# A change to a kernel

A Trainium2 kernel in raw Bass. Each change is traced through the code before it is run; then its result is given, and at the end why.

## The inputs

From the reference program:

~~~python
D_MODEL = 1024
BATCH = 1
SEQ = 1024
DEPTH = 2
DEC_BATCH = 8
DEC_SEQ = 1
PAST_LEN = 8192
PAGE_SIZE = 128
N_EVEN = (DEPTH + 1) // 2
N_ODD = DEPTH // 2
HG_H = 4
HG_DK = 128
HG_DV = D_MODEL // 2 // HG_H
NSA_H = 8
NSA_DH = D_MODEL // 2 // NSA_H
NSA_KV = 2
NSA_R = NSA_H // NSA_KV
NSA_BLK = 64
NSA_TOPK = 16
NSA_WINDOW = 512
NSA_CMP_HID = NSA_DH
NSA_QB = 128
NSA_Q = NSA_H * NSA_DH
GLA_H = 4
GLA_DK = D_MODEL // 2 // GLA_H
GLA_DV = D_MODEL // GLA_H
GLA_RANK = 16
GLA_TAU = 16.0
CHUNK = 32
D_FF = ((-(-8 * D_MODEL // 3) + 255) // 256) * 256
EPS = 1e-6
NEG = -1e30
TINY = 1e-30
HG_W = 2 * HG_H * HG_DK + 2 * HG_H * HG_DV
NSA_W = NSA_Q + 6 * NSA_KV * NSA_DH + 3 * NSA_H
EVEN_W = HG_W + NSA_W
EVEN_OUT = HG_H * HG_DV + NSA_H * NSA_DH
ODD_W = 2 * GLA_H * GLA_DK + 2 * GLA_H * GLA_DV + GLA_RANK
ODD_OUT = GLA_H * GLA_DV
kernel_name = 'hybrid_hgrn2_nsa_gla_decoder_step'
~~~

The reference program's inputs, by name, type and shape:

~~~text
x_prompt: float32 [1, 1024, 1024]
x_sample: float32 [8, 1, 1024]
cache_nsa_kv: float32 [1, 640, 128, 4, 2, 64]
cache_win_kv: float32 [1, 8, 512, 2, 2, 64]
state_hgrn: float32 [1, 8, 4, 128, 128]
state_gla: float32 [1, 8, 4, 128, 256]
page_table: int32 [8, 64]
w_in_even: float32 [1, 1024, 3352]
hg_lb_logits: float32 [2, 512]
hg_norm: float32 [1, 128]
nsa_cmp_pos: float32 [1, 2, 64, 64]
nsa_cmp_w1: float32 [1, 2, 4096, 64]
nsa_cmp_w2: float32 [1, 2, 64, 64]
w_out_even: float32 [1, 1024, 1024]
w_in_odd: float32 [1, 1024, 3088]
gla_wa2: float32 [1, 16, 512]
gla_ba: float32 [1, 512]
gla_norm: float32 [1, 256]
w_out_odd: float32 [1, 1024, 1024]
norm_mix: float32 [2, 1024]
norm_ffn: float32 [2, 1024]
norm_final: float32 [1024]
ffn_w13: float32 [2, 1024, 5632]
ffn_w2: float32 [2, 2816, 1024]
~~~

## The kernel

This version passes the check below. Parts that the changes do not touch are left out, as marked.

~~~python
from contextlib import ExitStack, contextmanager
import numpy as np
import concourse.bass as bass
from concourse import mybir
F32 = mybir.dt.float32
I32 = mybir.dt.int32
ALU = mybir.AluOpType
ACT = mybir.ActivationFunctionType
AX_X = mybir.AxisListType.X
ds = bass.ds
P = 128
DM = 1024
KT = DM // P
SEQ = 1024
NB = 8
# ... lines 16 to 18 left out
QT = SEQ // P
# ... lines 20 to 34 left out
HEADS = 4
# ... lines 36 to 40 left out
class Tally:
    def __init__(self, sem):
        self.sem, self.n, self.reg, self.start, self.per = sem, 0, None, 0, 0
# ... lines 44 to 53 left out
    def chain(self, eng, ins):
        self.up(ins)
# ... lines 56 to 61 stand in the diff
    def sem(name):
# ... lines 63 to 69 stand in the diff
    n = int(np.prod(shape))
# ... lines 71 to 75 left out
def alloc(nc, ctx, m):
    def sb(name, shape, dt=F32):
        return ctx.enter_context(nc.sbuf_tensor(name, shape, dt))
# ... lines 79 to 85 left out
    m.LB = sb("LB", [P, 2, HEADS])
# ... lines 87 to 90 left out
    m.PS = ctx.enter_context(nc.psum_tensor("PS", [P, 8, 512], F32))
# ... lines 92 to 94 left out
    m.w_in = [ctx.enter_context(nc.semaphore(f"w_in{i}")) for i in range(2)]
    m.acc_ready = [ctx.enter_context(nc.semaphore(f"acc_ready{i}")) for i in range(3)]
    m.acc_free = [ctx.enter_context(nc.semaphore(f"acc_free{i}")) for i in range(3)]
    m.pool = Tally(ctx.enter_context(nc.semaphore("pool_step")))
    m.act = Tally(ctx.enter_context(nc.semaphore("act_step")))
    m.dve = Tally(ctx.enter_context(nc.semaphore("dve_step")))
    m.t = 2
def load_tile(sp, m, off, src, kt, i=0, per=0):
    t = m.t + off
    sp.wait_ge(m.acc_ready[2], i * per + t - 1)
    sp.dma_start(m.WR[:, t % 2, 0:kt * P], src).then_inc(m.w_in[t % 2], 16)
# ... lines 106 to 119 left out
def setup(nc, m, d):
    with nc.semaphore("x_in") as x_in, nc.Block() as block:
# ... lines 122 to 165 left out
    with (nc.semaphore("sq_ready") as sq_ready, nc.semaphore("sq_added") as sq_added,
          nc.semaphore("ss_ready") as ss_ready, nc.semaphore("std_ready") as std_ready, nc.Block() as block):
# ... lines 168 to 289 left out
def lower_bounds(nc, m, d):
# ... lines 291 to 293 left out
    with nc.semaphore("logits_in") as logits_in, nc.semaphore("exp_ready") as exp_ready, nc.Block() as block:
# ... lines 295 to 307 left out
        after = t.n - 4
# ... lines 309 to 331 left out
def linear_attention(nc, m, d, gla):
    V = GV if gla else P
    VT = V // P
# ... lines 335 to 337 left out
    states_in, states_out, state_p = (d["gla_in"], d["gla_s"], d["gla_p"]) if gla else (d["hg_in"], d["hg_s"], d["hg_p"])
# ... lines 339 to 344 left out
    qT, kT, fT = take(TOK), take(TOK), None if gla else take(TOK)
    vT, gT = take(VT, TOK), take(VT, TOK)
# ... lines 347 to 356 left out
    GN = take(VT)
# ... lines 358 to 361 left out
    NBG = 1024 // V
    NG = NB // NBG
    S0 = X0[:, 0:1024].rearrange("p (b v) -> p b v", b=NBG)
    WA = X0[0:RANK + 1, 1024:1024 + HEADS * P]
# ... lines 366 to 371 left out
    CF = m.cum[:].rearrange("p a b -> p (a b)")
# ... lines 373 to 379 stand in the diff
        fs_ready = sem("fs_ready")
        wah_ready = sem("wah_ready")
        z_ready = sem("z_ready")
        ls_step = sem("ls_step")
        ln_step = sem("ln_step")
        nat_ready = sem("nat_ready")
        nat_read = sem("nat_read")
        smp_turned = sem("smp_turned")
        smp_step = sem("smp_step")
        sums_ready = sem("sums_ready")
        ex_ready = sem("ex_ready")
        qs_ready = sem("qs_ready")
        ks_ready = sem("ks_ready")
        a_ready = sem("a_ready")
        am_ready = sem("am_ready")
        as_ready = sem("as_ready")
        kt_ready = sem("kt_ready")
        kn_ready = sem("kn_ready")
        u_ready = sem("u_ready")
        s_ready = sem("s_ready")
        o_ready = sem("o_ready")
        o_read = sem("o_read")
        st_in = sem("st_in")
        st_out = sem("st_out")
        outer_ready = sem("outer_ready")
        st_ready = sem("st_ready")
        st_used = sem("st_used")
        sq_ready = sem("sq_ready")
        on_step = sem("on_step")
# ... lines 409 to 415 stand in the diff
                sp.dma_start(WA, d["wa2"]).then_inc(small_in, 16)
            sp.dma_start(GN, d["gla_gain"] if gla else d["hg_gain"]).then_inc(small_in, 16)
# ... lines 418 to 434 stand in the diff
        @block.tensor
        def _(pe):
            def turn(out, in_):
# ... lines 438 to 485 stand in the diff
                for c in range(QT):
                    if c + 1 < QT:
# ... lines 488 to 523 stand in the diff
                        else:
                            mm = turn(m.PS[:, 6 + n % 2, 0:P], ON[:, QT, v * P:(v + 1) * P])
                        mm.then_inc(turn_ready, 1)
        @block.scalar
        def _(act):
            def evac(off, dst, func, scale=1.0):
                for c, cols in CHUNKS:
# ... lines 531 to 578 stand in the diff
                    if c + 1 < QT:
# ... lines 580 to 605 stand in the diff
            def bc(x, *shape):
# ... lines 607 to 644 stand in the diff
                queries(0)
# ... lines 646 to 679 stand in the diff
                                                 in0=m.PS[:, 6 + n % 2:7 + n % 2, 0:t1 - t0], scalar=GN[:, v:v + 1],
                                                 in1=gT[:, v:v + 1, t0:t1], op0=ALU.mult, op1=ALU.mult)\
                           .then_inc(turn_read, 1)
    m.t += HEADS * NTL
# ... lines 684 to 717 left out
def prepare_attention(nc, m, d):
    NT = m.NT
    with (nc.semaphore("w_cmp_in") as w_cmp_in, nc.semaphore("z_ready") as z_ready,
          nc.semaphore("h_sum") as h_sum, nc.semaphore("h_ready") as h_ready,
          nc.semaphore("c_sum") as c_sum, nc.semaphore("c_read") as c_read,
          nc.semaphore("rows_out") as rows_out, nc.semaphore("v_turned") as v_turned, nc.semaphore("g_turned") as g_turned, nc.Block() as block):
# ... lines 724 to 774 left out
        def _(pe):
# ... lines 776 to 789 left out
            pe.wait_ge(h_ready, 2)
# ... lines 791 to 797 left out
            mm.then_inc(c_sum, 1)
# ... lines 799 to 801 left out
            mm.then_inc(c_sum, 1)
        @block.scalar
        def _(act):
            for kv in range(2):
                act.wait_ge(h_sum, kv + 1)
                act.activation(m.HC[:, kv], m.PS[0:DH, kv, 0:G * PBLK], ACT.Silu).then_inc(h_ready, 1)
# ... lines 808 to 811 left out
def attention(nc, m, d):
    assert PBLK <= TOPK
    NT, SS, PT, VN = m.NT, m.SS, m.PT, m.VN
    STEPS = [(g, kind, i) for g in range(G) for kind in range(2) for i in range(QT)]
    NS = len(STEPS)
    first_key = [0 if kind == 0 else max(0, i - WIN // P) for g, kind, i in STEPS]
    ntile = [i + 1 - f for (g, kind, i), f in zip(STEPS, first_key)]
    ngroup = [-(-n // 4) for n in ntile]
    before = np.cumsum([0] + ngroup).tolist()
    NGR = before[-1]
# ... lines 822 to 828 stand in the diff
        cp_step = sem("cp_step")
        cexp_ready = sem("cexp_ready")
        cpt_ready = sem("cpt_ready")
        cpt_read = sem("cpt_read")
        co_ready = sem("co_ready")
        co_read = sem("co_read")
        qk_ready = sem("qk_ready")
        s_ready = sem("s_ready")
        p_ready = sem("p_ready")
        pt_ready = sem("pt_ready")
        pt_read = sem("pt_read")
        pv_ready = sem("pv_ready")
        gr_ready = sem("gr_ready")
        coef_ready = sem("coef_ready")
        o_added = sem("o_added")
# ... lines 844 to 850 stand in the diff
                def scores(s):
# ... lines 852 to 890 stand in the diff
                        mm = pe.transpose(m.PS[0:DH, 4 + b, i % 4 * P:(i % 4 + 1) * P],
# ... lines 892 to 902 stand in the diff
                    turn_probs(s)
# ... lines 904 to 910 stand in the diff
                    mm.then_inc(ot_ready, 1)
        @block.scalar
# ... lines 913 to 931 stand in the diff
                for s in range(NS):
                    if s + 1 < NS:
# ... lines 934 to 947 stand in the diff
        def _(dve):
# ... lines 949 to 954 left out
            def cbc(x):
# ... lines 956 to 963 stand in the diff
                    bias = m.AS[:, g, SEQ - n:SEQ] if kind == 0 else m.AW[:, g, WIN + P - n:WIN + P]
                    dve.tensor_tensor_reduce(SS[:, s % 2, 0:n], sbank(s)[:, 0:n], bias, -1.0, 3e38, ALU.add, ALU.min,
# ... lines 966 to 1006 stand in the diff
                       .then_inc(co_read, 1)
# ... lines 1008 to 1024 stand in the diff
                score(0)
                score_waits(1)
                dve.tensor_copy(m.GR2, m.GR[:, :, 1:3]).then_inc(gr_ready, 1)
                score(1)
                for s in range(NS):
                    g, kind, i = STEPS[s]
# ... lines 1031 to 1038 stand in the diff
                        add(s - 1)
                add(NS - 1)
# ... lines 1041 to 1043 left out
def sample_memory(m):
# ... lines 1045 to 1095 left out
    m.OT = carve(W, 4356, (ROWS,), 0, DH)
# ... lines 1097 to 1103 stand in the diff
        gx_ready = sem("gx_ready")
# ... lines 1105 to 1107 left out
        pt_ready = sem("pt_ready")
        block = ctx.enter_context(nc.Block())
# ... lines 1110 to 1162 left out
        def _(dve):
# ... lines 1164 to 1207 left out
                                           v_new, ALU.mult))
# ... lines 1209 to 1215 stand in the diff
        h_sum = sem("h_sum")
# ... lines 1217 to 1241 stand in the diff
                                   start=(j == 0), stop=(j == 31))
# ... lines 1243 to 1257 stand in the diff
                        mm = pe.matmul(m.PS[u * DH:(u + 1) * DH, 5, g * DH:(g + 1) * DH], m.HS[:, u, 1, g],
                                       m.W2C[:, 1], start=True, stop=True)
# ... lines 1260 to 1281 stand in the diff
                                    m.PS[u * DH:(u + 1) * DH, 5, 0:P].rearrange("p (a b) -> p a b", b=DH))\
                       .then_inc(c_read, 1)
# ... lines 1284 to 1290 stand in the diff
        imp_sum, imp_ready = sem("imp_sum"), sem("imp_ready")
# ... lines 1292 to 1299 left out
        pt_ready, pt_read = sem("pt_ready"), sem("pt_read")
        pg_ready = sem("pg_ready")
        o_ready, ot_ready, place_ready = sem("o_ready"), sem("ot_ready"), sem("place_ready")
        block = ctx.enter_context(nc.Block())
# ... lines 1304 to 1316 left out
        def _(pe):
# ... lines 1318 to 1320 left out
            mm.then_inc(cs_ready, 1)
# ... lines 1322 to 1467 left out
        linear_attention(nc, m, d, gla=False)
# ... lines 1469 to 1473 left out
        linear_attention(nc, m, d, gla=True)
# ... lines 1475 to 1587 left out
~~~

## The check

Each version is built for the chip and then run in the instruction-level simulator with its race detector on. The run must end, and the outputs must be finite and agree with the reference within bounds. A version can fail by a data race, a semaphore race, a deadlock, NaN or inf, wrong values, a read of memory that it has not written, or a refusal by the build. The simulator fills memory that was never written with NaN and refuses most reads of bytes that still belong to an earlier tile. The race detector takes semaphore waits and drains, with what follows from them, as order. Queue order serves between TensorE's matmuls and transposes, except in the row-tile case below; on another engine it does not order a compute instruction's write after an earlier compute instruction's read, whatever the distance. It also counts as data races, when nothing orders them, two engines on one PSUM bank and 32-partition quadrant, reads included; two matmuls from different row tiles of one tiling mode into one bank and quadrant; and two Pool instructions in which different Q7 cores both read or both write the same 16 partitions, the cores being counted from each operand's start partition. A wait on an engine's compute instruction covers its earlier compute instructions. Most reads of SBUF or PSUM bytes last written under another tensor's name are refused, padding included.

## Change 1, to the kernel above

~~~diff
--- before.py
+++ after.py
@@ -56,6 +56,14 @@
         eng.wait_ge(self.sem, self.now())
 class Memory:
     pass
+ONE = 1
+@contextmanager
+def started(nc, sems):
+    for sem in sems:
+        nc.gpsimd.sem_inc(sem, ONE)
+    nc.all_engine_barrier()
+    with nc.Block() as block:
+        yield block
 @contextmanager
 def phase(nc, label):
     sems = []
@@ -63,7 +71,7 @@
         sems.append(nc.alloc_semaphore(f"{label}_{name}"))
         return sems[-1]
     with ExitStack() as ctx:
-        yield ctx, sem
+        yield ctx, sem, sems
     nc.clear_and_free_semaphores(sems)
     nc.all_engine_barrier()
 def carve(t, off, shape, p0=0, p1=P):
@@ -373,7 +381,7 @@
     b_x, b_y = m.PS[:, 3:6].rearrange("p a b -> p (a b)"), m.PS[:, 6:8].rearrange("p a b -> p (a b)")
     NLN = 0 if gla else 2
     NNAT = NLN + 2 * VT
-    with phase(nc, "gla" if gla else "hgrn") as (ctx, sem):
+    with phase(nc, "gla" if gla else "hgrn") as (ctx, sem, sems):
         small_in = sem("small_in")
         kf_ready = sem("kf_ready")
         lf_ready = sem("lf_ready")
@@ -409,7 +417,7 @@
         turn_ready = sem("turn_ready")
         turn_read = sem("turn_read")
         pst_out = sem("pst_out")
-        block = ctx.enter_context(nc.Block())
+        block = ctx.enter_context(started(nc, sems))
         @block.sync
         def _(sp):
             if gla:
@@ -418,17 +426,17 @@
             with sp.Fori(0, HEADS) as h:
                 for u in range(NTL):
                     load_tile(sp, m, u, w[ds(h * NTL + (woff + u), 1)], KT, h, NTL)
-            sp.wait_ge(st_out, HEADS * NG * 16)
-            sp.wait_ge(pst_out, HEADS * 16)
+            sp.wait_ge(st_out, HEADS * NG * 16 + ONE)
+            sp.wait_ge(pst_out, HEADS * 16 + ONE)
         @block.gpsimd
         def _(pool):
             with pool.Fori(0, HEADS) as h:
                 for c in range(QT):
-                    pool.wait_ge(ex_ready, h * QT + c + 1)
+                    pool.wait_ge(ex_ready, h * QT + c + 1 + ONE)
                     evac_wait(pool, m, 1, h, NTL)
                     if not gla:
-                        pool.wait_ge(kf_ready, h * 2 + 2)
-                    pool.wait_ge(u_ready, h * QT + max(c - 1, 0))
+                        pool.wait_ge(kf_ready, h * 2 + 2 + ONE)
+                    pool.wait_ge(u_ready, h * QT + max(c - 1, 0) + ONE)
                     pool.tensor_tensor(KS[:, c % 2], EX[:, 1:LEVELS + 2],
                                        kT[:, c * P:(c + 1) * P].unsqueeze(1).to_broadcast([P, LEVELS + 1, P]),
                                        ALU.mult).then_inc(ks_ready, 1)
@@ -438,48 +446,48 @@
                 n = in_.shape[0]
                 return pe.transpose(out, in_, m.ident[0:n, 0:n])
             with pe.Fori(0, HEADS) as h:
-                pe.wait_ge(o_read, h * (QT + 1))
-                pe.wait_ge(s_ready, h * (QT + 1))
+                pe.wait_ge(o_read, h * (QT + 1) + ONE)
+                pe.wait_ge(s_ready, h * (QT + 1) + ONE)
                 for u in range(NTL):
                     mm_tile(pe, m, u, KT, m.XN, h, NTL)
-                pe.wait_ge(turn_read, h * 3 * VT)
+                pe.wait_ge(turn_read, h * 3 * VT + ONE)
                 if gla:
-                    pe.wait_ge(wah_ready, h + 1)
+                    pe.wait_ge(wah_ready, h + 1 + ONE)
                     for c in range(QT):
                         pe.matmul(b_x[:, c * P:(c + 1) * P], A1[:, c * P:(c + 1) * P], WAH, start=True, stop=True)
                     pe.matmul(b_x[:, SEQ:TOK], WAH, A1[:, SEQ:TOK], start=True, stop=True).then_inc(z_ready, 1)
                 else:
-                    pe.wait_ge(lf_ready, h + 1)
+                    pe.wait_ge(lf_ready, h + 1 + ONE)
                 for n in range(NNAT):
                     src = fT if n < NLN else vT[:, (n - NLN) // 2]
                     if n == NLN:
                         evac_wait(pe, m, 1 + VT, h, NTL)
                     if n >= 2:
-                        pe.wait_ge(nat_read, h * NNAT + n - 1)
+                        pe.wait_ge(nat_read, h * NNAT + n - 1 + ONE)
                     for c in range(4):
                         j = n % 2 * 4 + c
                         mm = turn(m.PS[:, 6 + n % 2, c * P:(c + 1) * P], src[:, j * P:(j + 1) * P])
                     mm.then_inc(nat_ready, 1)
                 evac_wait(pe, m, NTL - 1, h, NTL)
                 if not gla:
-                    pe.wait_ge(kf_ready, h * 2 + 2)
+                    pe.wait_ge(kf_ready, h * 2 + 2 + ONE)
                 turn(m.PS[0:NB, 0, 0:P], kT[:, SEQ:TOK])
                 for v in range(VT):
                     mm = turn(m.PS[0:NB, 0, (1 + v) * P:(2 + v) * P], vT[:, v, SEQ:TOK])
                 mm.then_inc(smp_turned, 1)
-                pe.wait_ge(nat_read, (h + 1) * NNAT)
+                pe.wait_ge(nat_read, (h + 1) * NNAT + ONE)
                 if gla:
-                    pe.wait_ge(ln_step, h * 4 + 4)
-                pe.wait_ge(smp_step, h * 4 + 2)
+                    pe.wait_ge(ln_step, h * 4 + 4 + ONE)
+                pe.wait_ge(smp_step, h * 4 + 2 + ONE)
                 def sums(c):
-                    pe.wait_ge(ex_ready, h * QT + c)
+                    pe.wait_ge(ex_ready, h * QT + c + ONE)
                     for a, b in ((0, 512), (512, 1024), (1024, 1152)):
                         mm = pe.matmul(b_x[:, a:b], LN[:, c], CF[:, a:b], start=True, stop=True)
                     mm.then_inc(sums_ready, 1)
                 def outputs(c):
-                    pe.wait_ge(as_ready, h * QT + c + 1)
-                    pe.wait_ge(s_ready, h * (QT + 1) + c + 1)
-                    pe.wait_ge(o_read, h * (QT + 1) + c)
+                    pe.wait_ge(as_ready, h * QT + c + 1 + ONE)
+                    pe.wait_ge(s_ready, h * (QT + 1) + c + 1 + ONE)
+                    pe.wait_ge(o_read, h * (QT + 1) + c + ONE)
                     pe.matmul(m.PS[:, 1, 0:V], QS[:, c % 2, 0], S[:, c % 2], start=True, stop=False)
                     pe.matmul(m.PS[:, 1, 0:V], AS[:, c % 2], VN[:, c], start=False, stop=True).then_inc(o_ready, 1)
                 sums(0)
@@ -488,36 +496,36 @@
                         sums(c + 1)
                     if c >= 1:
                         outputs(c - 1)
-                    pe.wait_ge(qs_ready, (h * QT + c + 1) * 2)
-                    pe.wait_ge(ks_ready, h * QT + c + 1)
-                    pe.wait_ge(am_ready, h * QT + c)
+                    pe.wait_ge(qs_ready, (h * QT + c + 1) * 2 + ONE)
+                    pe.wait_ge(ks_ready, h * QT + c + 1 + ONE)
+                    pe.wait_ge(am_ready, h * QT + c + ONE)
                     for lv in range(LEVELS):
                         pe.matmul(b_y[:, lv * P:(lv + 1) * P], KS[:, c % 2, lv], QS[:, c % 2, 1 + lv],
                                   start=True, stop=True)
                     pe.matmul(b_y[:, LEVELS * P:], kT[:, c * P:(c + 1) * P], qT[:, c * P:(c + 1) * P],
                               start=True, stop=True).then_inc(a_ready, 1)
                     turn(m.PS[:, 0, 0:P], KS[:, c % 2, LEVELS]).then_inc(kt_ready, 1)
-                    pe.wait_ge(kn_ready, h * QT + c + 1)
-                    pe.wait_ge(s_ready, h * (QT + 1) + c + 1)
+                    pe.wait_ge(kn_ready, h * QT + c + 1 + ONE)
+                    pe.wait_ge(s_ready, h * (QT + 1) + c + 1 + ONE)
                     pe.matmul(m.PS[:, 2, 0:V], KN[:, c % 2], VN[:, c], start=True, stop=True).then_inc(u_ready, 1)
                 outputs(QT - 1)
-                pe.wait_ge(smp_step, h * 4 + 4)
+                pe.wait_ge(smp_step, h * 4 + 4 + ONE)
                 for g in range(NG):
-                    pe.wait_ge(st_ready, h * NB + g * NBG)
+                    pe.wait_ge(st_ready, h * NB + g * NBG + ONE)
                     for b in range(NBG):
                         mm = pe.matmul(b_x[:, b * V:(b + 1) * V], KM[:, g * NBG + b], VS, start=True, stop=True)
                     mm.then_inc(outer_ready, 1)
-                    pe.wait_ge(st_ready, h * NB + (g + 1) * NBG)
+                    pe.wait_ge(st_ready, h * NB + (g + 1) * NBG + ONE)
                     for b in range(NBG):
                         n = g * NBG + b
                         mm = pe.matmul(m.PS[0:NB, 5, 0:V], QM[:, n], S0[:, b], start=(n == 0), stop=(n == NB - 1))
                     mm.then_inc(st_used, 1)
-                pe.wait_ge(on_step, h * 2 + 2)
+                pe.wait_ge(on_step, h * 2 + 2 + ONE)
                 for v in range(VT):
                     for b in range(3):
                         n = v * 3 + b
                         if n >= 2:
-                            pe.wait_ge(turn_read, h * 3 * VT + n - 1)
+                            pe.wait_ge(turn_read, h * 3 * VT + n - 1 + ONE)
                         if b < 2:
                             for c in range(4):
                                 mm = turn(m.PS[:, 6 + n % 2, c * P:(c + 1) * P], ON[:, b * 4 + c, v * P:(v + 1) * P])
@@ -531,48 +539,48 @@
                     acc_wait(act, m, off, c, h, NTL)
                     act.activation(dst[:, cols], m.PS[:, c, 0:CH], func, scale=scale).then_inc(m.acc_free[c], 1)
             if gla:
-                act.wait_ge(small_in, 32)
+                act.wait_ge(small_in, 32 + ONE)
             with act.Fori(0, HEADS) as h:
-                act.wait_ge(st_out, h * (NG * 16))
-                act.wait_ge(st_used, h * NG)
+                act.wait_ge(st_out, h * (NG * 16) + ONE)
+                act.wait_ge(st_used, h * NG + ONE)
                 act.dma_start(S0, states_in[ds(h, 1), 0]).then_inc(st_in, 16)
                 if gla:
-                    act.wait_ge(z_ready, h)
+                    act.wait_ge(z_ready, h + ONE)
                     act.activation(WAH, WA[:, ds(h * P, P)], ACT.Copy).then_inc(wah_ready, 1)
-                act.wait_ge(smp_step, h * 4)
+                act.wait_ge(smp_step, h * 4 + ONE)
                 evac(0, qT, ACT.Copy if gla else ACT.Silu, P ** -0.5 if gla else 1.0)
                 evac(1, kT if gla else fT, ACT.Copy if gla else ACT.Sigmoid)
                 for v in range(VT):
                     evac(2 + v, vT[:, v], ACT.Copy)
-                act.wait_ge(turn_read, h * 3 * VT)
+                act.wait_ge(turn_read, h * 3 * VT + ONE)
                 for v in range(VT):
                     evac(2 + VT + v, gT[:, v], ACT.Silu if gla else ACT.Sigmoid)
                 if gla:
-                    act.wait_ge(z_ready, h + 1)
+                    act.wait_ge(z_ready, h + 1 + ONE)
                     act.activation(XF[:, 0:TOK], b_x[:, 0:TOK], ACT.Abs).then_inc(ls_step, 1)
-                    act.wait_ge(ls_step, h * 3 + 1)
+                    act.wait_ge(ls_step, h * 3 + 1 + ONE)
                     act.activation(XF[:, 0:TOK], XF[:, 0:TOK], ACT.Exp, scale=-1.0).then_inc(ls_step, 1)
-                    act.wait_ge(ls_step, h * 3 + 2)
+                    act.wait_ge(ls_step, h * 3 + 2 + ONE)
                     act.activation(XF[:, 0:TOK], XF[:, 0:TOK], ACT.Ln, bias=1.0).then_inc(ls_step, 1)
-                    act.wait_ge(ln_step, h * 4 + 4)
+                    act.wait_ge(ln_step, h * 4 + 4 + ONE)
                     act.activation(FS, FS, ACT.Exp).then_inc(fs_ready, 1)
                 else:
-                    act.wait_ge(kf_ready, h * 2 + 2)
+                    act.wait_ge(kf_ready, h * 2 + 2 + ONE)
                     act.activation(FS, fT[:, SEQ:TOK], ACT.Copy).then_inc(fs_ready, 1)
                     act.activation(fT[:, 0:SEQ], fT[:, 0:SEQ], ACT.Ln).then_inc(lf_ready, 1)
                 for n in range(NNAT):
-                    act.wait_ge(nat_ready, h * NNAT + n + 1)
+                    act.wait_ge(nat_ready, h * NNAT + n + 1 + ONE)
                     b, v = n % 2, (n - NLN) // 2
                     dst = LN[:, b * 4:(b + 1) * 4] if n < NLN else VN[:, b * 4:(b + 1) * 4, v * P:(v + 1) * P]
                     act.activation(dst, m.PS[:, 6 + b, :].rearrange("p (a b) -> p a b", a=4), ACT.Copy)\
                        .then_inc(nat_read, 1)
                 def expo(c):
-                    act.wait_ge(sums_ready, h * QT + c + 1)
-                    act.wait_ge(qs_ready, (h * QT + c) * 2)
-                    act.wait_ge(ks_ready, h * QT + c)
+                    act.wait_ge(sums_ready, h * QT + c + 1 + ONE)
+                    act.wait_ge(qs_ready, (h * QT + c) * 2 + ONE)
+                    act.wait_ge(ks_ready, h * QT + c + ONE)
                     act.activation(XF, b_x[:, 0:(LEVELS + 2) * P], ACT.Exp).then_inc(ex_ready, 1)
                 def out(c):
-                    act.wait_ge(o_ready, h * QT + c + 1)
+                    act.wait_ge(o_ready, h * QT + c + 1 + ONE)
                     act.activation(ON[:, c], m.PS[:, 1, 0:V], ACT.Copy).then_inc(o_read, 1)
                 expo(0)
                 for c in range(QT):
@@ -580,26 +588,26 @@
                         expo(c + 1)
                     if c >= 1:
                         out(c - 1)
-                    act.wait_ge(kt_ready, h * QT + c + 1)
+                    act.wait_ge(kt_ready, h * QT + c + 1 + ONE)
                     act.activation(KN[:, c % 2], m.PS[:, 0, 0:P], ACT.Copy).then_inc(kn_ready, 1)
                 out(QT - 1)
-                act.wait_ge(s_ready, (h + 1) * (QT + 1))
+                act.wait_ge(s_ready, (h + 1) * (QT + 1) + ONE)
                 act.dma_start(state_p[ds(h, 1)], S[:, 0]).then_inc(pst_out, 16)
                 for g in range(NG):
-                    act.wait_ge(st_ready, h * NB + (g + 1) * NBG)
+                    act.wait_ge(st_ready, h * NB + (g + 1) * NBG + ONE)
                     act.dma_start(states_out[ds(h, 1), g], S0).then_inc(st_out, 16)
                     if g + 1 < NG:
-                        act.wait_ge(st_out, h * (NG * 16) + (g + 1) * 16)
-                        act.wait_ge(st_used, h * NG + g + 1)
+                        act.wait_ge(st_out, h * (NG * 16) + (g + 1) * 16 + ONE)
+                        act.wait_ge(st_used, h * NG + g + 1 + ONE)
                         act.dma_start(S0, states_in[ds(h, 1), g + 1]).then_inc(st_in, 16)
-                act.wait_ge(st_used, (h + 1) * NG)
+                act.wait_ge(st_used, (h + 1) * NG + ONE)
                 act.activation(ON[0:NB, QT], m.PS[0:NB, 5, 0:V], ACT.Copy).then_inc(o_read, 1)
-                act.wait_ge(o_read, (h + 1) * (QT + 1))
+                act.wait_ge(o_read, (h + 1) * (QT + 1) + ONE)
                 for c in range(QT + 1):
                     n = P if c < QT else NB
                     act.activation(AM[0:n, 0:VT].rearrange("p a b -> p (a b)"), ON[0:n, c], ACT.Square,
                                    accum_out=SSQ[0:n, c:c + 1]).then_inc(sq_ready, 1)
-                    act.wait_ge(sq_ready, h * (QT + 2) + c + 1)
+                    act.wait_ge(sq_ready, h * (QT + 2) + c + 1 + ONE)
                 act.activation(SSQ, SSQ, ACT.Sqrt, bias=EPS, scale=1.0 / V).then_inc(sq_ready, 1)
         @block.vector
         def _(dve):
@@ -607,38 +615,38 @@
                 return x.to_broadcast([x.shape[0], *shape])
             m.dve.up(dve.memset(SSQ, 1.0))
             m.dve.chain(dve, dve.memset(ON[:, QT], 0.0))
-            dve.wait_ge(small_in, 32 if gla else 16)
+            dve.wait_ge(small_in, (32 if gla else 16) + ONE)
             with dve.Fori(0, HEADS) as h:
                 if gla:
-                    dve.wait_ge(ls_step, h * 3 + 3)
+                    dve.wait_ge(ls_step, h * 3 + 3 + ONE)
                     LF = LN.rearrange("p a b -> p (a b)")
                     dve.scalar_tensor_tensor(out=LF, in0=b_x[:, 0:SEQ], scalar=0.0, in1=XF[:, 0:SEQ],
                                              op0=ALU.min, op1=ALU.subtract).then_inc(ln_step, 1)
                     dve.scalar_tensor_tensor(out=FS, in0=b_x[:, SEQ:TOK], scalar=0.0, in1=XF[:, SEQ:TOK],
                                              op0=ALU.min, op1=ALU.subtract).then_inc(ln_step, 1)
-                    dve.wait_ge(ln_step, h * 4 + 2)
+                    dve.wait_ge(ln_step, h * 4 + 2 + ONE)
                     dve.tensor_scalar(LF, LF, 1.0 / TAU, None, ALU.mult).then_inc(ln_step, 1)
                     dve.tensor_scalar(FS, FS, 1.0 / TAU, None, ALU.mult).then_inc(ln_step, 1)
                 else:
                     evac_wait(dve, m, 1, h, NTL)
                     dve.tensor_scalar(fT, fT, m.LB[:, 1, ds(h, 1)], m.LB[:, 0, ds(h, 1)], ALU.mult, ALU.add)\
                        .then_inc(kf_ready, 1)
-                    dve.wait_ge(kf_ready, h * 2 + 1)
+                    dve.wait_ge(kf_ready, h * 2 + 1 + ONE)
                     dve.tensor_scalar(kT, fT, -1.0, 1.0, ALU.mult, ALU.add).then_inc(kf_ready, 1)
-                dve.wait_ge(smp_turned, h + 1)
+                dve.wait_ge(smp_turned, h + 1 + ONE)
                 dve.tensor_copy(KS8, m.PS[0:NB, 0, 0:P]).then_inc(smp_step, 1)
                 dve.tensor_copy(VS, m.PS[0:NB, 0, P:P + V]).then_inc(smp_step, 1)
-                dve.wait_ge(smp_step, h * 4 + 2)
+                dve.wait_ge(smp_step, h * 4 + 2 + ONE)
                 dve.tensor_tensor(KM, bc(KS8.unsqueeze(1), NB, P),
                                   bc(m.ident[0:NB, 0:NB].unsqueeze(2), NB, P), ALU.mult).then_inc(smp_step, 1)
                 dve.tensor_tensor(QM, bc(qT[:, SEQ:TOK].unsqueeze(1), NB, NB), m.eye8[:], ALU.mult).then_inc(smp_step, 1)
-                dve.wait_ge(pst_out, h * 16)
+                dve.wait_ge(pst_out, h * 16 + ONE)
                 dve.memset(S[:, 0], 0.0).then_inc(s_ready, 1)
                 def queries(c):
-                    dve.wait_ge(ex_ready, h * QT + c + 1)
+                    dve.wait_ge(ex_ready, h * QT + c + 1 + ONE)
                     dve.tensor_copy(DEC[:, c:c + 1], EX[:, 0, P - 1:P]).then_inc(qs_ready, 1)
                     if c >= 2:
-                        dve.wait_ge(o_ready, h * QT + c - 1)
+                        dve.wait_ge(o_ready, h * QT + c - 1 + ONE)
                     dve.tensor_tensor(QS[:, c % 2], EX[:, 0:LEVELS + 1],
                                       bc(qT[:, c * P:(c + 1) * P].unsqueeze(1), LEVELS + 1, P),
                                       ALU.mult).then_inc(qs_ready, 1)
@@ -646,34 +654,34 @@
                 for c in range(QT):
                     if c + 1 < QT:
                         queries(c + 1)
-                    dve.wait_ge(a_ready, h * QT + c + 1)
+                    dve.wait_ge(a_ready, h * QT + c + 1 + ONE)
                     dve.tensor_tensor(AM, b_y.rearrange("p (a b) -> p a b", b=P), m.lmask[:], ALU.mult)\
                        .then_inc(am_ready, 1)
-                    dve.wait_ge(am_ready, h * QT + c + 1)
+                    dve.wait_ge(am_ready, h * QT + c + 1 + ONE)
                     dve.tensor_reduce(AS[:, c % 2], AM.rearrange("p l t -> p t l"), AX_X, ALU.add)\
                        .then_inc(as_ready, 1)
-                    dve.wait_ge(u_ready, h * QT + c + 1)
-                    dve.wait_ge(s_ready, h * (QT + 1) + c + 1)
+                    dve.wait_ge(u_ready, h * QT + c + 1 + ONE)
+                    dve.wait_ge(s_ready, h * (QT + 1) + c + 1 + ONE)
                     if c >= 1:
-                        dve.wait_ge(o_ready, h * QT + c)
+                        dve.wait_ge(o_ready, h * QT + c + ONE)
                     dve.scalar_tensor_tensor(out=S[:, (c + 1) % 2], in0=S[:, c % 2], scalar=DEC[:, c:c + 1],
                                              in1=m.PS[:, 2, 0:V], op0=ALU.mult, op1=ALU.add).then_inc(s_ready, 1)
-                dve.wait_ge(fs_ready, h + 1)
+                dve.wait_ge(fs_ready, h + 1 + ONE)
                 for g in range(NG):
-                    dve.wait_ge(st_in, (h * NG + g + 1) * 16)
-                    dve.wait_ge(outer_ready, h * NG + g + 1)
+                    dve.wait_ge(st_in, (h * NG + g + 1) * 16 + ONE)
+                    dve.wait_ge(outer_ready, h * NG + g + 1 + ONE)
                     for b in range(NBG):
                         n = g * NBG + b
                         dve.scalar_tensor_tensor(out=S0[:, b], in0=S0[:, b], scalar=FS[:, n:n + 1],
                                                  in1=b_x[:, b * V:(b + 1) * V], op0=ALU.mult, op1=ALU.add)\
                            .then_inc(st_ready, 1)
-                dve.wait_ge(sq_ready, (h + 1) * (QT + 2))
+                dve.wait_ge(sq_ready, (h + 1) * (QT + 2) + ONE)
                 dve.reciprocal(SSQ, SSQ).then_inc(on_step, 1)
-                dve.wait_ge(on_step, h * 2 + 1)
+                dve.wait_ge(on_step, h * 2 + 1 + ONE)
                 dve.tensor_tensor(ON, ON, bc(SSQ.unsqueeze(2), QT + 1, V), ALU.mult).then_inc(on_step, 1)
                 for v in range(VT):
                     for b in range(3):
-                        dve.wait_ge(turn_ready, (h * VT + v) * 3 + b + 1)
+                        dve.wait_ge(turn_ready, (h * VT + v) * 3 + b + 1 + ONE)
                         t0, t1 = (b * 512, b * 512 + 512) if b < 2 else (SEQ, TOK)
                         n = v * 3 + b
                         dve.scalar_tensor_tensor(out=m.O[:, ds(h * VT + v, 1), t0:t1],
@@ -822,7 +830,7 @@
     assert NGR % 2 == 0
     def sbank(s):
         return m.PS[:, s % 2 * 2:s % 2 * 2 + 2].rearrange("p a b -> p (a b)")
-    with phase(nc, "attention") as (ctx, sem):
+    with phase(nc, "attention") as (ctx, sem, sems):
         q_ready = sem("q_ready")
         bias_ready = sem("bias_ready")
         cs_ready = sem("cs_ready")
@@ -844,7 +852,7 @@
         ot_ready = sem("ot_ready")
         ot_read = sem("ot_read")
         zeroed = m.dve.n + 2
-        block = ctx.enter_context(nc.Block())
+        block = ctx.enter_context(started(nc, sems))
         @block.tensor
         def _(pe):
             with pe.Fori(0, R) as r:
@@ -852,39 +860,39 @@
                     g, kind, i = STEPS[s]
                     k0, k1 = first_key[s] * P, (i + 1) * P
                     if s < 2:
-                        pe.wait_ge(ot_read, r * 2)
-                    pe.wait_ge(s_ready, r * NS + max(s - 1, 0))
+                        pe.wait_ge(ot_read, r * 2 + ONE)
+                    pe.wait_ge(s_ready, r * NS + max(s - 1, 0) + ONE)
                     for a in range(k0, k1, 512):
                         b = min(a + 512, k1)
                         mm = pe.matmul(sbank(s)[:, a - k0:b - k0], m.QP[:, g, i * P:(i + 1) * P],
                                        NT[:, TKS if kind == 0 else TKW, a:b], start=True, stop=True)
                     mm.then_inc(qk_ready, 1)
                 def turn_probs(s):
-                    pe.wait_ge(p_ready, r * NS + s + 1)
+                    pe.wait_ge(p_ready, r * NS + s + 1 + ONE)
                     for b in range(ngroup[s]):
                         n = before[s] + b
-                        pe.wait_ge(pt_read, r * NGR + max(n - 1, 0))
+                        pe.wait_ge(pt_read, r * NGR + max(n - 1, 0) + ONE)
                         for j in range(b * 4, min(b * 4 + 4, ntile[s])):
                             mm = pe.transpose(m.PS[:, 4 + n % 2, (j % 4) * P:(j % 4 + 1) * P],
                                               SS[:, s % 2, j * P:(j + 1) * P], m.ident[:])
                         mm.then_inc(pt_ready, 1)
                 def values(s):
                     g, kind, i = STEPS[s]
-                    pe.wait_ge(pt_read, r * NGR + before[s] + ngroup[s])
-                    pe.wait_ge(o_added, r * NS + max(s - 1, 0))
+                    pe.wait_ge(pt_read, r * NGR + before[s] + ngroup[s] + ONE)
+                    pe.wait_ge(o_added, r * NS + max(s - 1, 0) + ONE)
                     for j in range(ntile[s]):
                         mm = pe.matmul(m.PS[:, 6 + s % 2, 0:P], PT[:, s % 2, j], VN[:, kind, first_key[s] + j],
                                        start=(j == 0), stop=(j == ntile[s] - 1))
                     mm.then_inc(pv_ready, 1)
-                pe.wait_ge(q_ready, (r + 1) * 2)
-                pe.wait_ge(o_added, r * NS)
+                pe.wait_ge(q_ready, (r + 1) * 2 + ONE)
+                pe.wait_ge(o_added, r * NS + ONE)
                 for i in range(QT):
                     for g in range(G):
                         c0 = (i * G + g) * PBLK
                         mm = pe.matmul(m.PS[:, 7, c0:c0 + PBLK], m.QP[:, g, i * P:(i + 1) * P], m.KCT,
                                        start=True, stop=True)
                 mm.then_inc(cs_ready, 1)
-                pe.wait_ge(cp_step, (r + 1) * 9)
+                pe.wait_ge(cp_step, (r + 1) * 9 + ONE)
                 scores(0)
                 for b in range(2):
                     for i in range(b * 4, b * 4 + 4):
@@ -892,11 +900,11 @@
                                           m.PC[:, i].rearrange("p a b -> p (a b)"), m.ident[:])
                     mm.then_inc(cpt_ready, 1)
                 for b in range(2):
-                    pe.wait_ge(cpt_read, r * 2 + b + 1)
+                    pe.wait_ge(cpt_read, r * 2 + b + 1 + ONE)
                     for i in range(b * 4, b * 4 + 4):
                         mm = pe.matmul(m.PS[:, 6 + b, i % 4 * P:(i % 4 + 1) * P], m.PCT[:, i], m.VCB, start=True, stop=True)
                     mm.then_inc(co_ready, 1)
-                pe.wait_ge(co_read, r * 2 + 2)
+                pe.wait_ge(co_read, r * 2 + 2 + ONE)
                 for s in range(NS):
                     if s + 1 < NS:
                         scores(s + 1)
@@ -904,7 +912,7 @@
                     if s >= 1:
                         values(s - 1)
                 values(NS - 1)
-                pe.wait_ge(o_added, (r + 1) * NS)
+                pe.wait_ge(o_added, (r + 1) * NS + ONE)
                 for b in range(2):
                     for i in range(b * 4, b * 4 + 4):
                         mm = pe.transpose(m.PS[:, b, i % 4 * P:(i % 4 + 1) * P], m.OH[:, i], m.ident[:])
@@ -913,19 +921,19 @@
         def _(act):
             with act.Fori(0, R) as r:
                 act.wait_ge(m.dve.sem, zeroed)
-                act.wait_ge(qk_ready, r * NS)
+                act.wait_ge(qk_ready, r * NS + ONE)
                 for g in range(G):
                     half = slice(g * DH, (g + 1) * DH)
                     act.activation(m.QP[half, g:g + 1], NT[half, ds(r, 1), 0:SEQ], ACT.Copy).then_inc(q_ready, 1)
-                act.wait_ge(cp_step, r * 9 + 3)
+                act.wait_ge(cp_step, r * 9 + 3 + ONE)
                 act.activation(m.SC, m.SC, ACT.Exp).then_inc(cexp_ready, 1)
                 for b in range(2):
-                    act.wait_ge(cpt_ready, r * 2 + b + 1)
+                    act.wait_ge(cpt_ready, r * 2 + b + 1 + ONE)
                     act.activation(m.PCT[:, b * 4:b * 4 + 4], m.PS[0:DH, 4 + b, :].rearrange("p (a b) -> p a b", b=P),
                                    ACT.Copy).then_inc(cpt_read, 1)
                 def expo(s):
                     n = ntile[s] * P
-                    act.wait_ge(s_ready, r * NS + s + 1)
+                    act.wait_ge(s_ready, r * NS + s + 1 + ONE)
                     act.activation(SS[:, s % 2, 0:n], SS[:, s % 2, 0:n], ACT.Exp, bias=m.MX[:, s:s + 1], scale=-1.0,
                                    accum_out=m.SM[:, s:s + 1]).then_inc(p_ready, 1)
                 expo(0)
@@ -934,14 +942,14 @@
                         expo(s + 1)
                     for b in range(ngroup[s]):
                         n = before[s] + b
-                        act.wait_ge(pt_ready, r * NGR + n + 1)
-                        act.wait_ge(pv_ready, r * NS + max(s - 1, 0))
+                        act.wait_ge(pt_ready, r * NGR + n + 1 + ONE)
+                        act.wait_ge(pv_ready, r * NS + max(s - 1, 0) + ONE)
                         j0, j1 = b * 4, min(b * 4 + 4, ntile[s])
                         act.activation(PT[:, s % 2, j0:j1],
                                        m.PS[:, 4 + n % 2, 0:(j1 - j0) * P].rearrange("p (a b) -> p a b", b=P),
                                        ACT.Copy).then_inc(pt_read, 1)
                 for b in range(2):
-                    act.wait_ge(ot_ready, r * 2 + b + 1)
+                    act.wait_ge(ot_ready, r * 2 + b + 1 + ONE)
                     act.activation(m.O[:, ds(r + HEADS, 1), b * 512:b * 512 + 512], m.PS[:, b:b + 1, :], ACT.Copy)\
                        .then_inc(ot_read, 1)
         @block.vector
@@ -956,8 +964,8 @@
                 return x.unsqueeze(2).to_broadcast([P, QT, G, PBLK])
             with dve.Fori(0, R) as r:
                 def score_waits(s):
-                    dve.wait_ge(qk_ready, r * NS + s + 1)
-                    dve.wait_ge(pt_ready, r * NGR + (before[s - 1] if s else 0))
+                    dve.wait_ge(qk_ready, r * NS + s + 1 + ONE)
+                    dve.wait_ge(pt_ready, r * NGR + (before[s - 1] if s else 0) + ONE)
                 def score(s):
                     g, kind, i = STEPS[s]
                     n = ntile[s] * P
@@ -966,41 +974,41 @@
                                              m.MX[:, s:s + 1]).then_inc(s_ready, 1)
                 for g in range(G):
                     slope = m.NSL[:, ds(r, 1), g:g + 1].rearrange("p a b -> p (a b)")
-                    dve.wait_ge(s_ready, r * NS)
+                    dve.wait_ge(s_ready, r * NS + ONE)
                     dve.scalar_tensor_tensor(out=m.AS[:, g], in0=m.DIST, scalar=slope, in1=m.CAUSAL,
                                              op0=ALU.mult, op1=ALU.add).then_inc(bias_ready, 1)
                     dve.scalar_tensor_tensor(out=m.AW[:, g], in0=m.DIST[:, SEQ - WIN - P:SEQ], scalar=slope,
                                              in1=m.WINDOW, op0=ALU.mult, op1=ALU.add).then_inc(bias_ready, 1)
-                    dve.wait_ge(cpt_ready, r * 2)
+                    dve.wait_ge(cpt_ready, r * 2 + ONE)
                     dve.scalar_tensor_tensor(out=m.SC[:, :, g], in0=m.CDIST, scalar=slope, in1=m.CNEG,
                                              op0=ALU.mult, op1=ALU.add).then_inc(bias_ready, 1)
-                dve.wait_ge(coef_ready, r * NS * 2)
+                dve.wait_ge(coef_ready, r * NS * 2 + ONE)
                 dve.tensor_copy(m.GR, m.GN.rearrange("p a b r g -> p (a b) r g")[:, :, ds(r, 1), :]
                                 .rearrange("p a r g -> p a (r g)").rearrange("p (a b) g -> p a b g", b=3))\
                    .then_inc(bias_ready, 1)
-                dve.wait_ge(bias_ready, (r + 1) * 7)
-                dve.wait_ge(cs_ready, r + 1)
+                dve.wait_ge(bias_ready, (r + 1) * 7 + ONE)
+                dve.wait_ge(cs_ready, r + 1 + ONE)
                 dve.tensor_tensor(m.SC, m.SC, m.PS[:, 7, 0:256].rearrange("p (a b c) -> p a b c", a=QT, b=G), ALU.add)\
                    .then_inc(cp_step, 1)
-                dve.wait_ge(cp_step, r * 9 + 1)
+                dve.wait_ge(cp_step, r * 9 + 1 + ONE)
                 dve.tensor_reduce(m.MC, m.SC, AX_X, ALU.max).then_inc(cp_step, 1)
-                dve.wait_ge(cp_step, r * 9 + 2)
+                dve.wait_ge(cp_step, r * 9 + 2 + ONE)
                 dve.tensor_tensor(m.SC, m.SC, pbc(m.MC), ALU.subtract).then_inc(cp_step, 1)
-                dve.wait_ge(cexp_ready, r + 1)
+                dve.wait_ge(cexp_ready, r + 1 + ONE)
                 dve.tensor_tensor(m.SC, m.SC, cbc(m.CVALID), ALU.mult).then_inc(cp_step, 1)
-                dve.wait_ge(cp_step, r * 9 + 4)
+                dve.wait_ge(cp_step, r * 9 + 4 + ONE)
                 dve.tensor_reduce(m.RC, m.SC, AX_X, ALU.add).then_inc(cp_step, 1)
-                dve.wait_ge(cp_step, r * 9 + 5)
+                dve.wait_ge(cp_step, r * 9 + 5 + ONE)
                 dve.tensor_scalar(m.RC, m.RC, TINY, None, ALU.max).then_inc(cp_step, 1)
-                dve.wait_ge(cp_step, r * 9 + 6)
+                dve.wait_ge(cp_step, r * 9 + 6 + ONE)
                 dve.reciprocal(m.RC, m.RC).then_inc(cp_step, 1)
-                dve.wait_ge(cp_step, r * 9 + 7)
+                dve.wait_ge(cp_step, r * 9 + 7 + ONE)
                 dve.tensor_tensor(m.RC, m.RC, m.GR[:, :, 0], ALU.mult).then_inc(cp_step, 1)
-                dve.wait_ge(cp_step, r * 9 + 8)
+                dve.wait_ge(cp_step, r * 9 + 8 + ONE)
                 dve.tensor_tensor(m.PC[:, :, :, 0:PBLK], m.SC, pbc(m.RC), ALU.mult).then_inc(cp_step, 1)
                 for b in range(2):
-                    dve.wait_ge(co_ready, r * 2 + b + 1)
-                    dve.wait_ge(ot_ready, r * 2)
+                    dve.wait_ge(co_ready, r * 2 + b + 1 + ONE)
+                    dve.wait_ge(ot_ready, r * 2 + ONE)
                     if b == 1:
                         score_waits(0)
                     dve.tensor_copy(m.OH[:, b * 4:b * 4 + 4], m.PS[:, 6 + b, :].rearrange("p (a b) -> p a b", b=P))\
@@ -1008,17 +1016,17 @@
                 def add(s):
                     g, kind, i = STEPS[s]
                     part = m.OH[:, i, g * DH:(g + 1) * DH]
-                    dve.wait_ge(coef_ready, (r * NS + s + 1) * 2)
-                    dve.wait_ge(pv_ready, r * NS + s + 1)
+                    dve.wait_ge(coef_ready, (r * NS + s + 1) * 2 + ONE)
+                    dve.wait_ge(pv_ready, r * NS + s + 1 + ONE)
                     if kind == 0:
-                        dve.wait_ge(co_read, r * 2 + 2)
+                        dve.wait_ge(co_read, r * 2 + 2 + ONE)
                     else:
-                        dve.wait_ge(o_added, r * NS + s - QT + 1)
+                        dve.wait_ge(o_added, r * NS + s - QT + 1 + ONE)
                     dve.scalar_tensor_tensor(out=part, in0=m.PS[:, 6 + s % 2, g * DH:(g + 1) * DH],
                                              scalar=m.SM[:, s:s + 1], in1=part, op0=ALU.mult, op1=ALU.add)\
                        .then_inc(o_added, 1)
                 def invert(s):
-                    dve.wait_ge(p_ready, r * NS + s + 1)
+                    dve.wait_ge(p_ready, r * NS + s + 1 + ONE)
                     if s + 2 < NS:
                         score_waits(s + 2)
                     dve.reciprocal(m.SM[:, s:s + 1], m.SM[:, s:s + 1]).then_inc(coef_ready, 1)
@@ -1031,8 +1039,8 @@
                     invert(s)
                     if s + 2 < NS:
                         score(s + 2)
-                    dve.wait_ge(gr_ready, r + 1)
-                    dve.wait_ge(coef_ready, (r * NS + s) * 2 + 1)
+                    dve.wait_ge(gr_ready, r + 1 + ONE)
+                    dve.wait_ge(coef_ready, (r * NS + s) * 2 + 1 + ONE)
                     dve.tensor_tensor(m.SM[:, s:s + 1], m.SM[:, s:s + 1], m.GR2[:, i, kind, g:g + 1], ALU.mult)\
                        .then_inc(coef_ready, 1)
                     if s >= 1:
@@ -1097,7 +1105,7 @@
     m.TV = carve(W, 4420, (ROWS,), 0, DH)
 def sample_window(nc, m, d):
     C = m.CT
-    with phase(nc, "window") as (ctx, sem):
+    with phase(nc, "window") as (ctx, sem, sems):
         table_in, win_in = sem("table_in"), sem("win_in")
         sn_ready = sem("sn_ready")
         pe_step, act_step = sem("pe_step"), sem("act_w")
@@ -1209,7 +1217,7 @@
             t.chain(dve, dve.tensor_tensor(m.OWT, m.OWT, m.PS[0:DH, 5, 0:ROWS], ALU.add))
 def sample_compress(nc, m, d):
     HALF = NPG // 2
-    with phase(nc, "compress") as (ctx, sem):
+    with phase(nc, "compress") as (ctx, sem, sems):
         tab_in, w_in = sem("tab_in"), sem("w_cmp_in")
         page_in = [sem(f"page_in{u}") for u in range(2)]
         bias_sum, bias_ready = sem("bias_sum"), sem("bias_ready")
@@ -1217,25 +1225,25 @@
         h_ready = sem("h_ready")
         c_sum = sem("c_sum")
         c_read = sem("c_read")
-        block = ctx.enter_context(nc.Block())
+        block = ctx.enter_context(started(nc, sems))
         @block.sync
         def _(sp):
             sp.dma_start(m.PTAB, d["pages"]).then_inc(tab_in, 16)
             sp.dma_start(m.W1C, d["w1_c"]).then_inc(w_in, 16)
             sp.dma_start(m.PEJ, d["pe_c"]).then_inc(w_in, 16)
             sp.dma_start(m.W2C, d["w2_hd"]).then_inc(w_in, 16)
-            sp.wait_ge(tab_in, 16)
+            sp.wait_ge(tab_in, 16 + ONE)
             with sp.Fori(0, NB) as b:
                 for u in range(2):
                     with sp.Fori(0, HALF) as n:
                         page = sp.value_load(m.PTAB[0:1, ds(b * NPG + (n + u * HALF), 1)], min_val=0,
                                              max_val=d["cmp"].shape[0] - 1)
-                        sp.wait_ge(h_sum, b * 2 + max(u - 1, 0))
+                        sp.wait_ge(h_sum, b * 2 + max(u - 1, 0) + ONE)
                         sp.dma_start(m.PB[:, u, ds(n, 1)].rearrange("p n a b c -> p n (a b c)"), d["cmp"][ds(page, 1)]
                                      .rearrange("n p c -> p n c")).then_inc(page_in[u], 16)
         @block.tensor
         def _(pe):
-            pe.wait_ge(w_in, 48)
+            pe.wait_ge(w_in, 48 + ONE)
             for kv in range(2):
                 for j in range(32):
                     mm = pe.matmul(m.PS[0:DH, 7, kv:kv + 1], m.W1C[:, kv, j], m.PEJ[:, kv, j:j + 1],
@@ -1243,15 +1251,15 @@
             mm.then_inc(bias_sum, 1)
             with pe.Fori(0, NB) as b:
                 for u in range(2):
-                    pe.wait_ge(page_in[u], b * (HALF * 16) + HALF * 16)
-                    pe.wait_ge(h_ready, b * 4 + max(u - 1, 0) * 2)
+                    pe.wait_ge(page_in[u], b * (HALF * 16) + HALF * 16 + ONE)
+                    pe.wait_ge(h_ready, b * 4 + max(u - 1, 0) * 2 + ONE)
                     for kv in range(2):
                         for j in range(32):
                             mm = pe.matmul(m.PS[0:DH, u * 2 + kv, 0:P].rearrange("p (a b) -> p a b", b=4),
                                            m.W1C[:, kv, j], m.PB[:, u, :, kv, j], start=(j == 0), stop=(j == 31))
                     mm.then_inc(h_sum, 1)
-                    pe.wait_ge(h_ready, b * 4 + u * 2 + 2)
-                    pe.wait_ge(c_read, b * 4 + u * 2)
+                    pe.wait_ge(h_ready, b * 4 + u * 2 + 2 + ONE)
+                    pe.wait_ge(c_read, b * 4 + u * 2 + ONE)
                     pe.matmul(m.PS[:, 4, 0:P], m.W2C.rearrange("p a b -> p (a b)"), m.HS[:, u, 0].rearrange("p a b -> p (a b)"),
                               start=True, stop=True)
                     for g in range(G):
@@ -1260,22 +1268,22 @@
                     mm.then_inc(c_sum, 1)
         @block.scalar
         def _(act):
-            act.wait_ge(bias_ready, 1)
+            act.wait_ge(bias_ready, 1 + ONE)
             with act.Fori(0, NB) as b:
                 for u in range(2):
-                    act.wait_ge(h_sum, b * 2 + u + 1)
-                    act.wait_ge(c_sum, b * 2 + max(u - 1, 0))
+                    act.wait_ge(h_sum, b * 2 + u + 1 + ONE)
+                    act.wait_ge(c_sum, b * 2 + max(u - 1, 0) + ONE)
                     for kv in range(2):
                         act.activation(m.HS[:, u, kv].rearrange("p g (n h) -> p n g h", h=2),
                                        m.PS[0:DH, u * 2 + kv, 0:P].rearrange("p (n g h) -> p n g h", g=G, h=2),
                                        ACT.Silu, bias=m.BIA[:, kv:kv + 1]).then_inc(h_ready, 1)
         @block.vector
         def _(dve):
-            dve.wait_ge(bias_sum, 1)
+            dve.wait_ge(bias_sum, 1 + ONE)
             dve.tensor_copy(m.BIA, m.PS[0:DH, 7, 0:2]).then_inc(bias_ready, 1)
             with dve.Fori(0, NB) as b:
                 for u in range(2):
-                    dve.wait_ge(c_sum, b * 2 + u + 1)
+                    dve.wait_ge(c_sum, b * 2 + u + 1 + ONE)
                     dve.tensor_copy(m.KCS[:, ds(b * G, G), u * BLK:(u + 1) * BLK],
                                     m.PS[0:DH, 4, 0:P].rearrange("p (a b) -> p a b", b=BLK)).then_inc(c_read, 1)
                     dve.tensor_copy(m.VCS[u * DH:(u + 1) * DH, ds(b * G, G)],
@@ -1284,7 +1292,7 @@
 def sample_select(nc, m, d):
     C = m.CT
     NK = TOPK * BLK
-    with phase(nc, "select") as (ctx, sem):
+    with phase(nc, "select") as (ctx, sem, sems):
         ptj_in = sem("ptj_in")
         cs_ready, cs_neg, ce_ready = sem("cs_ready"), sem("cs_neg"), sem("ce_ready")
         pc_ready = sem("pc_ready")
~~~

### Trace

1. Hunks in diff order.
   - `ONE`, `started`: Pool adds 1 to each listed semaphore, then `all_engine_barrier()`, then `nc.Block()`.
   - `phase`: yields `sems` as a third value.
   - `linear_attention`: the unpack, the block entry, and every wait on a phase semaphore get `+ ONE` (SP, Pool, PE, ACT, DVE).
   - `attention`: unpack, block entry, and waits on PE, ACT and DVE.
   - `sample_window`: unpack only.
   - `sample_compress`: unpack, block entry, waits on SP, PE, ACT and DVE.
   - `sample_select`: unpack only.
   - No buffer, PSUM bank, shape or index changes.

2. Is every semaphore in `sems` when `started(nc, sems)` runs? `phase` yields the list object that `sem()` appends to. In `linear_attention` the last one is `pst_out = sem("pst_out")`, just before the block line. In `attention` it is `ot_read`, followed only by `zeroed`. In `sample_compress` it is `c_read`. The `page_in` comprehension and the tuple assignments come earlier. `enter_context` runs the generator body at that point, so all are raised to 1.

3. Does each phase unpack agree? Five `with phase(...)` lines now take `(ctx, sem, sems)`: hgrn/gla, attention, window, compress, select. Window and select keep `block = ctx.enter_context(nc.Block())` (line 1108 is printed for window), so their semaphores start at 0 and their waits stay unshifted. The loop variable `sem` in `started` is local and shadows nothing in the callers.

4. Can a body wait run before the +1, or the +1 be lost? `sem_inc` is on Pool, then the barrier joins all engines, so every block instruction follows it. A sequencer increment by itself does not signal completion of engine work, but none is being signalled here. On the other side, `nc.clear_and_free_semaphores(sems)` is followed by `nc.all_engine_barrier()`, so a reused number is cleared before the next phase's Pool increment. Phases that follow a `with nc.semaphore(...)` block (lower_bounds before hgrn, `prepare_attention` before `attention`) depend on whether a number that it used comes back uncleared; that code is not printed. This stays as a residual risk.

5. Is any wait on a raised semaphore left unshifted? It would then be one increment weak.
   - SP, linear: `st_out` and `pst_out` are shifted; `load_tile` uses `m.acc_ready` and `m.w_in`, which are not phase semaphores.
   - Pool: `ex_ready`, `kf_ready`, `u_ready` shifted.
   - PE: `o_read`, `s_ready`, `turn_read`, `wah_ready`, `lf_ready`, `nat_read`, `kf_ready`, `ln_step`, `smp_step`, `ex_ready`, `as_ready`, `qs_ready`, `ks_ready`, `am_ready`, `kn_ready`, `st_ready`, `on_step` shifted.
   - ACT: `small_in` through the `sq_ready` loop shifted; `evac` waits on acc semaphores only.
   - DVE: `small_in` through `turn_ready` shifted, `(32 if gla else 16) + ONE` with correct parentheses.
   - Attention: the only plain wait printed is `act.wait_ge(m.dve.sem, zeroed)`, a Tally semaphore outside `sems`. Lines 949 to 954 are left out.
   - Compress: all waits on `tab_in`, `w_in`, `h_sum`, `page_in`, `h_ready`, `c_read`, `bias_ready`, `c_sum`, `bias_sum` are shifted.
   No printed wait was missed.

6. Is any wait shifted on a semaphore that is not raised, giving a deadlock? Each shifted name is created by `sem(...)` in its own phase. `evac_wait`, `mm_tile`, `acc_wait` and the Tally waits are untouched.

7. Numbers for `s_ready` in linear attention, QT=8. It starts at 1. For h=0 PE needs 0+1, met. The DVE memset makes 2; `outputs(0)` waits 0+0+1+1 = 2. The update at c=0 makes 3, c=7 makes 10; ACT waits (0+1)*9+1 = 10. For h=3 the final value is 1+36 = 37 and ACT waits 4*9+1 = 37. The same increments as before satisfy each wait.

8. Numbers for `qs_ready`, two per chunk: for h=0, c=0 PE waits 2+1 = 3, which is 1 plus the DEC and QS increments. A middle trip h=1, c=3 waits (8+3+1)*2+1 = 25, after 24 increments. For attention `cp_step`, nine increments per r: PE waits (r+1)*9+1, so 10 at r=0 and 37 at r=3, both reached exactly.

9. DMA semaphores. `st_in` for hgrn: V=128, NBG=8, NG=1. DVE waits (0+0+1)*16+1 = 17. One DMA contributes 16 over the base 1, so 17 still needs all sixteen parts; a partial count gives at most 16. The last trip waits 65. For gla NBG=4, NG=2, and the last wait is 129. `small_in` in gla is 33 after two loads; `w_in` is 49 after three; `page_in[u]` with HALF=32 is 513 for b=0 and 4097 for b=7. The next batch on the same `page_in[u]` is gated by `h_sum`, so its increments cannot fill in for missing ones.

10. Is a DMA semaphore starting at 1 legal? The Trainium skill's page on DMA tells kernel authors to dedicate one semaphore, have it at 0 at first DMA use, and wait for multiples of 16. Here `small_in`, `st_in`, `st_out`, `pst_out`, `tab_in`, `w_in` and `page_in` break all three. By the same page each participating engine writes +1 and the sequencer adds the rest, which is additive and lands on 17 exactly. Arithmetic therefore holds, but a checker that enforces the rule would refuse the kernel. No printed line settles whether one exists.

11. Could the race detector see two sources meeting one wait? Pool's +1 is ordered before all body increments and waits by the barrier. Waits at value 1 (h=0) are met by it alone, and waits above 1 need the producer's increments too. In `act.wait_ge(st_out, ONE)` at h=0 nothing else has been added. No ambiguous increment arises.

12. Do Pool and build limits matter? `sem_inc` adds a few dozen short Pool sequencer instructions per phase with no data operand. The wait expressions remain loop-variable affine with a different constant. The largest value goes from 4096 to 4097, an ordinary step.

13. Weighing. The shift is uniform, base and thresholds move together, and the barrier closes the start-up race. The riskiest new item is raising DMA-completion semaphores to 1 before their first DMA; `dve.wait_ge(st_in, (h * NG + g + 1) * 16 + ONE)` closes it arithmetically, since 17 requires the full 16. The remaining doubt is a builder or simulator rule on DMA semaphore values, then the numbers reused after `nc.semaphore`. The forecast is that the version will pass.

Verdict before the run: it passes the check (chance of passing: 70 in 100).

### Result

The version passed the check.

## Why change 1 passed

A near version failed with a semaphore race:

~~~text
SemaphoreRace: DVE (I-8042) waits for semaphore $136 gla_small_in >= 32, which can be met part-way through SP (I-6979) (incremented it to 17), SP (I-6980) (incremented it to 33): on hardware the wait may pass before all of it has landed.
~~~

From that version to this one:

~~~diff
--- before.py
+++ after.py
@@ -616,5 +616,5 @@
             m.dve.up(dve.memset(SSQ, 1.0))
             m.dve.chain(dve, dve.memset(ON[:, QT], 0.0))
-            dve.wait_ge(small_in, 32 if gla else 16 + ONE)
+            dve.wait_ge(small_in, (32 if gla else 16) + ONE)
             with dve.Fori(0, HEADS) as h:
                 if gla:
~~~

`started` raises every semaphore of the phases that enter through it (hgrn, gla, attention, compress) by 1 on Pool. `all_engine_barrier()` then orders that before any block instruction. Old waits stay equivalent only if each threshold also rises by exactly 1.

The easiest place to slip is the one threshold that was a bare conditional expression before the change: `dve.wait_ge(small_in, (32 if gla else 16) + ONE)`. In the gla phase two SP loads take `small_in` from 1 to 17 to 33. The wait is for 33, so both loads must land in full. In the hgrn phase one load gives 17 and the wait is for 17.

The near version wrote `32 if gla else 16 + ONE`. Python reads that as 32 for gla and 17 otherwise. Its message names `gla_small_in >= 32` against the steps to 17 and 33: with 31 of the 32 DMA increments landed, the count is already 32. The parentheses prevent this.

The deciding rule is in the message ("the wait may pass before all of it has landed") and agrees with the Trainium skill's DMA page, where only the full increment means that all data has landed.

That page also says a DMA semaphore must be 0 at first DMA use, with waits for multiples of 16. This check accepted a base of 1; whether a chip does is not run.

The trace in hindsight. The forecast was right. Step 5 decided it by noting `(32 if gla else 16) + ONE` "with correct parentheses"; step 9 supplied the count of 33 after two loads and showed on `st_in` why the base must be carried into the threshold. Two side details are false, and neither bears on the verdict. Step 3 puts the window phase's block line at 1108, but by the left-out markers it is line 1109. Step 12 speaks of a few dozen `sem_inc` instructions per phase, but `compress` has only ten semaphores. The pass settles, for this check and for this kernel's SP and ACT DMAs, the doubt in step 10 about a rule against a base of 1, and for this kernel the doubt in step 4 about numbers reused after `nc.semaphore`. It does not settle step 10's skill-page rule for a chip. Step 5 left DVE lines 949 to 954 of `attention` open, and step 3 spoke of window and select waits that are largely unprinted.

To carry over. When a change offsets semaphores and all their waits by a constant, evaluate each threshold for every branch, conditional expressions first, and check that a wait on DMA completions equals the base plus the full increments of all the loads it covers.
